# A change to a kernel

A Trainium2 kernel in Tile for eight cores. Each change is traced through the code before it is run; then its result is given, and at the end why.

## The inputs

From the reference program:

~~~python
D_MODEL = 1024
BATCH = 1
SEQ = 256
DEPTH = 1
RET_HEADS = 4
RET_QK_DIM = 64
RET_V_DIM = 128
RET_CHUNK = 128
RET_WIDTH = RET_HEADS * RET_V_DIM
MOBA_HEADS = 8
MOBA_HEAD_DIM = 64
MOBA_WIDTH = MOBA_HEADS * MOBA_HEAD_DIM
MOBA_BLOCK = 256
MOBA_TOPK = 3
MOBA_QBLOCK = 64
REL_BUCKETS = 32
REL_MAX_DIST = 128
D_FF = -(-8 * D_MODEL // (3 * 256)) * 256
MIX_WIDTH = RET_WIDTH + MOBA_WIDTH
IN_COLS = 2 * RET_HEADS * RET_QK_DIM + 2 * RET_WIDTH + 3 * MOBA_WIDTH
EPS = 1e-6
ROPE_BASE = 10000.0
kernel_name = "hybrid_retention_moba_sandwich_block"
_drawn_inputs = setup_float32
def setup_float32(seed: int = 0) -> dict:
    key = jax.random.key(0)
    ks = jax.random.split(key, 12)
    f32 = jnp.float32
    def w(k, shape, fan_in):
        return jax.random.normal(k, shape, f32) * fan_in ** -0.5
    def gain(k):
        return 1.0 + 0.02 * jax.random.normal(k, (DEPTH, D_MODEL), f32)
    return {
        "x": jax.random.normal(ks[0], (BATCH, SEQ, D_MODEL), f32),
        "w_in": w(ks[1], (DEPTH, D_MODEL, IN_COLS), D_MODEL),
        "w_out": w(ks[2], (DEPTH, MIX_WIDTH, D_MODEL), MIX_WIDTH),
        "pre_mix_norm": gain(ks[3]),
        "post_mix_norm": gain(ks[4]),
        "pre_ffn_norm": gain(ks[5]),
        "post_ffn_norm": gain(ks[6]),
        "rel_bias": 0.5 * jax.random.normal(ks[7], (REL_BUCKETS, MOBA_HEADS), f32),
        "w_gate": w(ks[8], (DEPTH, D_MODEL, D_FF), D_MODEL),
        "w_up": w(ks[9], (DEPTH, D_MODEL, D_FF), D_MODEL),
        "w_down": w(ks[10], (DEPTH, D_FF, D_MODEL), D_FF),
    }
def setup_float32(seed=0):
    import zlib
    import numpy as np
    out = dict(_drawn_inputs(seed))
    spreads = {}
    factors = {'post_mix_norm': 3.484, 'pre_ffn_norm': 3.235, 'post_ffn_norm': 4.753}
    for name, (base, spread) in spreads.items():
        noise = np.random.default_rng([zlib.crc32(name.encode()), seed]).standard_normal(out[name].shape)
        drawn = base * np.exp(spread * noise) if base else spread * noise
        out[name] = __import__('jax').numpy.asarray(drawn.astype(out[name].dtype))
    for name, factor in factors.items():
        out[name] = (out[name] * factor).astype(out[name].dtype)
    return out
def setup_inputs():
    return {k: jnp.asarray(v).astype(jnp.bfloat16) for k, v in setup_float32(0).items()}
~~~

## The kernel

This version passes the check below.

~~~python
import math
import numpy as np
import ml_dtypes
import concourse.bass as bass
from concourse import mybir
BF = mybir.dt.bfloat16
F32 = mybir.dt.float32
F32R = mybir.dt.float32r
ACTF = mybir.ActivationFunctionType
ALU = mybir.AluOpType
AX = mybir.AxisListType
ENG = mybir.EngineType
EPS = 1e-6
def input_shard_spec():
    c8 = ("core_a", "core_b", "hbm")
    return {
        "w_gate": (None, None, c8),
        "w_up": (None, None, c8),
        "w_down": (None, c8, None),
    }
def _consts():
    bf = ml_dtypes.bfloat16
    p = np.arange(128)
    half = 32
    inv = 10000.0 ** (-np.arange(half, dtype=np.float64) / half)
    pos = np.arange(256, dtype=np.float64)
    ang = pos[None, :] * inv[:, None]
    c, s = np.cos(ang), np.sin(ang)
    cos = np.concatenate([c, c, c / 8, c / 8], 0)
    sin = np.concatenate([s, -s, s / 8, -s / 8], 0)
    lg = np.log1p(-np.exp(np.linspace(math.log(1 / 32), math.log(1 / 512), 4)))
    ret = np.zeros((4, 128, 512), np.float32)
    for h in range(4):
        dq = np.exp((pos - 128) * lg[h])
        d = np.concatenate([np.tile(dq, (64, 1)), np.tile(1.0 / dq, (64, 1))], 0)
        ret[h] = np.concatenate([cos * d, sin * d], 1)
    n = 255 - np.arange(384)
    nn = np.maximum(n, 0)
    nf = np.maximum(nn, 1).astype(np.float32)
    large = 16 + (np.log(nf / np.float32(16)) / np.float32(math.log(128 / 16)) * np.float32(16)).astype(np.int32)
    large = np.minimum(large, 31)
    buck = np.where(nn < 16, nn, large)
    hot = np.zeros((33, 384), np.float32)
    m = np.arange(384)
    hot[buck, m] = np.where(n >= 0, 1.0, 0.0)
    hot[32, m] = np.where(n >= 0, 0.0, -1e30)
    sel = np.zeros((4, 192), np.float32)
    sel[p // 32, p] = 1.0
    sel[p[0:64] // 32 + 2 * (p[0:64] % 2), 128 + p[0:64]] = 1.0
    return sel.astype(bf), ret.astype(bf), hot.astype(bf)
def kernel(tc, ins, outs):
    nc = tc.nc
    out = outs[0]
    names = ("sel", "ret", "hot")
    C = {k: nc.inline_tensor(a, "c_" + k) for k, a in zip(names, _consts())}
    x = ins["x"][0]
    w_in = ins["w_in"][0]
    w_out = ins["w_out"][0]
    with (
        tc.sbuf_pool(name="sb", bufs=1) as sb,
        tc.tile_pool(name="ps", bufs=1, space=bass.MemoryType.PSUM) as psp,
        tc.manual_schedule(engines={ENG.PE, ENG.Activation, ENG.DVE, ENG.SP}),
    ):
        def S(name, shape, dt=BF):
            return sb.tile(shape, dt, name=name, tag=name)
        def P(name, bank, shape, dt=F32):
            return psp.tile(shape, dt, name=name, tag=f"bank{bank}")
        x_sb = S("x_sb", [128, 2, 1024])
        win = S("win", [128, 8, 384])
        ident = S("ident", [128, 128])
        anti = S("anti", [128, 128])
        bsum = S("bsum", [128, 128], F32)
        big = S("big", [128, 128])
        esel = S("esel", [128, 2, 32])
        sel = S("sel", [4, 192])
        bs16 = S("bs16", [64, 64], F32)
        g2 = S("g2", [64, 256])
        g4 = S("g4", [4, 3, 256])
        rtab = S("rtab", [128, 512])
        swap = S("swap", [128, 128])
        mask = S("mask", [128, 128])
        hot = S("hot", [33, 384])
        rb = S("rb", [33, 8])
        g1r = S("g1r", [8, 128])
        wout = S("wout", [128, 8, 1024])
        wgu = S("wgu", [128, 8, 704])
        wd = S("wd", [128, 3, 1024])
        xs = S("xs", [128, 256])
        gn = S("gn", [128, 2, 256])
        eps = S("eps", [128, 1], F32)
        ones = S("ones", [128, 128])
        identf = S("identf", [128, 128], F32)
        junk = S("junk", [128, 512])
        def act(out, in_, f, **k):
            return nc.scalar.activation(out, in_, f, **k)
        def rsqrt(dst, src, n, tmp):
            act(tmp, src, ACTF.Ln, scale=1.0 / n, bias=eps[0:src.shape[0], :])
            act(dst, tmp, ACTF.Exp, scale=-0.5)
        mm = nc.tensor.matmul
        jp = P("jp", 7, [128, 512])
        def warm(n, cols=256):
            for _ in range(n):
                mm(jp[:, 0:cols], lhsT=junk[:, 0:128], rhs=junk[:, 0:cols], start=True, stop=True)
        nc.vector.memset(rb[:], 1.0)
        xv = x.rearrange("(t p) f -> p t f", p=128)
        wv = w_in.rearrange("(k p) c -> p k c", p=128)
        wo = w_out.rearrange("(r p) n -> p r n", p=128)
        nc.sync.dma_start(out=x_sb[:, 0, :], in_=xv[:, 0, :])
        nc.scalar.dma_start(out=x_sb[:, 1, :], in_=xv[:, 1, :])
        nc.scalar.dma_start(out=g1r[:], in_=ins["pre_mix_norm"].rearrange("o (k p) -> (o k) p", p=128))
        nc.gpsimd.dma_start(out=hot[:], in_=C["hot"][:, :])
        nc.scalar.dma_start(out=rb[0:32, :], in_=ins["rel_bias"][:, :])
        nc.scalar.preload_act_table_set("natural_log_exp_and_others")
        for dst, base, mult, step, cmpop in ((ident, 0, 1, -1, ALU.is_equal), (identf, 0, 1, -1, ALU.is_equal),
                                             (anti, -127, 1, 1, ALU.is_equal), (mask, 0, -1, 1, ALU.is_ge)):
            nc.gpsimd.memset(dst[:], 1.0)
            nc.gpsimd.affine_select(out=dst[:], in_=dst[:], compare_op=cmpop, fill=0.0, base=base,
                                    pattern=[[step, 128]], channel_multiplier=mult)
            if dst is identf:
                nc.gpsimd.dma_start(out=sel[:], in_=C["sel"][:, :])
                for i, nm in enumerate(("post_mix_norm", "pre_ffn_norm", "post_ffn_norm")):
                    nc.gpsimd.dma_start(out=g4[:, i, :], in_=ins[nm].rearrange("o (q f) -> (o q) f", q=4))
        def hit(view, base, pattern):
            nc.gpsimd.affine_select(out=view, in_=view, compare_op=ALU.not_equal, fill=fillv, base=base,
                                    pattern=pattern, channel_multiplier=1)
        nc.gpsimd.memset(bsum[:], 0.0)
        fillv = 1.0 / 1024
        for i in range(4):
            hit(bsum[:].rearrange("p (b c) -> p b c", b=4), -32 * i, [[0, 4], [-1, 32]])
        nc.gpsimd.memset(bs16[:], 0.0)
        for g in range(2):
            for d in range(2):
                hit(bs16[:].rearrange("p (g a z) -> p g a z", g=2, z=2), -32 * g - d, [[0, 2], [-2, 16], [0, 2]])
        nc.gpsimd.memset(big[:], 1e28)
        fillv = 0.0
        hit(big[:], 0, [[-1, 128]])
        nc.gpsimd.memset(esel[:], 0.0)
        fillv = 1.0
        for z in range(2):
            ez = esel[:, z, :].rearrange("p (a z) -> p z a", z=2)[:, z, :]
            for i in range(8):
                hit(ez, -16 * i, [[-1, 16]])
        nc.vector.memset(junk[:], 0.0)
        nc.vector.memset(eps[:], EPS)
        nc.vector.memset(ones[:], 1.0)
        warm(6)
        sw4 = swap[:].rearrange("p (b s c) -> p b s c", b=2, s=2)
        id4 = ident[:].rearrange("p (b s c) -> p b s c", b=2, s=2)
        for i in range(2):
            nc.vector.tensor_copy(sw4[:, :, i, :], id4[:, :, 1 - i, :])
        pid = nc.partition_id()
        j4 = pid % 4
        mixT = S("mixT", [128, 8, 32])
        mf = mixT[:].rearrange("p s f -> p (s f)")
        def own(arm):
            pick = S(f"pick{arm}", [128, 32])
            nc.vector.tensor_copy(pick[:], ident[:, bass.ds(j4 * 32, 32)])
            xsp = P(f"xsp{arm}", 2, [128, 256])
            def go():
                for q in range(4):
                    mm(xsp[32 * q:32 * q + 32, :], lhsT=pick[:], rhs=x_sb[:, arm, 256 * q:256 * q + 256],
                       start=True, stop=True)
                return lambda: nc.vector.tensor_copy(xs[:], xsp[:])
            return go
        def front(arm, mid=None, bve=None):
            def N(s):
                return f"{s}_{arm}"
            ss = S(N("ss"), [128, 2], F32)
            sq = S(N("sq"), [128, 1024])
            lr = S(N("lr"), [128, 2], F32)
            r1 = S(N("r1"), [128, 2], F32)
            warm(5)
            hT = S(N("hT"), [128, 8, 256])
            xt = [P(N(f"xt{i}"), (4, 5, 3, 6)[i], [128, 2, 256], BF) for i in range(4)]
            g1 = S(N("g1"), [128, 8], F32)
            def xT(t, ks):
                for k in ks:
                    nc.tensor.transpose(xt[k // 2][:, k % 2, t * 128:t * 128 + 128],
                                        x_sb[:, t, k * 128:k * 128 + 128], ident[:])
            xT(0, range(8))
            g1p = P(N("g1p"), 2, [128, 8], BF)
            nc.tensor.transpose(g1p[:], g1r[:], ident[0:8, 0:8])
            nc.vector.tensor_copy(g1[:], g1p[:])
            xT(1, range(4))
            if arm == 1:
                mid()
            xT(1, range(4, 8))
            for t in range(2):
                act(sq[:], x_sb[:, t, :], ACTF.Square, accum_out=ss[:, t:t + 1])
            if arm == 1:
                bve()
            for k in (0, 1, 2, 3, 4, 5, 7, 6):
                if k < 6 + arm:
                    nc.vector.tensor_scalar(hT[:, k, :], xt[k // 2][:, k % 2, :], g1[:, k:k + 1], None, ALU.mult)
                else:
                    act(hT[:, k, :], xt[k // 2][:, k % 2, :], ACTF.Copy, scale=g1[:, k:k + 1])
            rsqrt(r1[:], ss[:], 1024, lr[:])
            A = P(N("A"), 0, [128, 256])
            B = P(N("B"), 1, [128, 256])
            V = [P(N(f"V{t}"), 2 * (1 - t), [128, 128]) for t in range(2)] if arm == 0 else P(N("V"), 2, [128, 2, 128])
            rbp = P(N("rbp"), 3, [128, 256])
            rbc = S(N("rbc"), [128, 256], F32)
            oA, oB, oV = (0, 256, 128) if arm == 0 else (0, 128, 256)
            def pA(T, o, kk):
                for k in range(kk, kk + 4):
                    mm(T[:], lhsT=win[:, k, o:o + 128], rhs=hT[:, k, :], start=k == 0, stop=k == 7)
            def pV(kk):
                for k in range(kk, kk + 4):
                    for t in range(2):
                        mm(V[t][:] if arm == 0 else V[:, t, :], lhsT=hT[:, k, t * 128:t * 128 + 128],
                           rhs=win[:, k, oV:oV + 128], start=k == 0 and t * arm == 0, stop=k == 7 and (t == 1 or arm == 0))
            def pR():
                for t in range(2):
                    rt = r1[:, t:t + 1]
                    mm(rbp[:, t * 128:t * 128 + 128],
                       lhsT=bass.AP(tensor=rt.tensor, offset=rt.offset, ap=[rt.ap[0], [0, 128]]),
                       rhs=identf[:], start=True, stop=True)
                act(rbc[:], rbp[:], ACTF.Copy)
            v = S(N("v"), [128, 2, 128])
            def vevac():
                act(v[:, 0, :], V[0][:], ACTF.Copy, scale=r1[:, 0:1])
                nc.vector.tensor_scalar(v[:, 1, :], V[1][:], r1[:, 1:2], None, ALU.mult)
            pA(A, oA, 0)
            if arm == 0:
                pA(A, oA, 4)
                pR()
            else:
                pA(B, oB, 0)
                pA(A, oA, 4)
                pR()
                pA(B, oB, 4)
            return (A, B, V, rbc, v, vevac, r1, lambda: pA(B, oB, 0), lambda: pA(B, oB, 4),
                    lambda: pV(0), lambda: pV(4))
        def gate_wgu():
            nc.vector.memset(wgu[0:1, :, 0:1], 0.0)
            nc.vector.memset(wgu[0:1, :, 384:385], 0.0)
        with tc.If(pid < 4) as cmp:
            for o, c in ((0, 0), (64, 256)):
                nc.sync.dma_start(out=win[:, :, o:o + 64], in_=wv[:, :, bass.ds(j4 * 64 + c, 64)])
            nc.sync.dma_start(out=rtab[:], in_=C["ret"][bass.ds(j4, 1), :, :].rearrange("o p f -> (o p) f"))
            for o, c in ((256, 1024), (128, 512)):
                for kk in (0, 4):
                    nc.sync.dma_start(out=win[:, kk:kk + 4, o:o + 128],
                                      in_=wv[:, kk:kk + 4, bass.ds(j4 * 128 + c, 128)])
            nc.sync.dma_start(out=wout[:, 0, 0:256], in_=wo[:, 0, 0:256])
            A, B, V, rbc, v, vevac, r1, B0, B4, V0, V4 = front(0)
            ab = S("ab", [128, 2, 256])
            for i in range(2):
                nc.vector.tensor_tensor(ab[:, i, :], A[:], rtab[:, i * 256:i * 256 + 256], ALU.mult)
            B0()
            qk = [P(f"qk{i}", 4 + i, [64, 256]) for i in range(2)]
            for i in range(2):
                mm(qk[i][:], lhsT=ident[:, i * 64:i * 64 + 64], rhs=ab[:, 0, :], start=True, stop=False)
            for i in range(2):
                mm(qk[i][:], lhsT=swap[:, i * 64:i * 64 + 64], rhs=ab[:, 1, :], start=False, stop=True)
            B4()
            V0()
            qs = S("qs", [64, 256])
            ks = S("ks", [64, 256])
            nc.vector.tensor_tensor(qs[:], qk[0][:], rbc[0:64, :], ALU.mult)
            act(ks[:], qk[1][:], ACTF.Copy)
            gr = S("gr", [128, 256], F32)
            nc.vector.tensor_tensor(gr[:], B[:], rbc[:], ALU.mult)
            eg = S("eg", [128, 256], F32)
            grc = S("grc", [128, 256], F32)
            nc.vector.tensor_scalar(grc[:], gr[:], -40.0, None, ALU.max)
            std = P("std", 6, [128, 2, 128])
            sto = P("sto", 3, [128, 128])
            mm(std[:, 0, :], lhsT=ks[:, 0:128], rhs=qs[:, 0:128], start=True, stop=False)
            mm(std[:, 1, :], lhsT=ks[:, 128:256], rhs=qs[:, 128:256], start=False, stop=True)
            mm(sto[:], lhsT=ks[:, 0:128], rhs=qs[:, 128:256], start=True, stop=True)
            V4()
            sd = S("sd", [128, 2, 128])
            so = S("so", [128, 128])
            for t in range(2):
                nc.vector.scalar_tensor_tensor(sd[:, t, :], std[:, t, :], r1[:, t:t + 1], mask[:], ALU.mult, ALU.mult)
            act(so[:], sto[:], ACTF.Copy, scale=r1[:, 0:1])
            act(eg[:], grc[:], ACTF.Exp, scale=-1.0)
            vevac()
            act(eg[:], eg[:], ACTF.Ln, bias=1.0)
            orp = [P(f"orp{t}", 4 + t, [128, 128]) for t in range(2)]
            mm(orp[0][:], lhsT=v[:, 0, :], rhs=sd[:, 0, :], start=True, stop=True)
            mm(orp[1][:], lhsT=v[:, 0, :], rhs=so[:], start=True, stop=False)
            mm(orp[1][:], lhsT=v[:, 1, :], rhs=sd[:, 1, :], start=False, stop=True)
            osq = S("osq", [128, 2, 128])
            ssp = [P(f"ssp{t}", 1 + 2 * t, [128, 128]) for t in range(2)]
            og = S("og", [128, 256], F32)
            lro = S("lro", [128, 256], F32)
            rro = S("rro", [128, 256], F32)
            cols = [slice(128 * t, 128 * t + 128) for t in range(2)]
            gox = own(0)
            for t in range(2):
                act(osq[:, t, :], orp[t][:], ACTF.Square)
                mm(ssp[t][:], lhsT=ones[:], rhs=osq[:, t, :], start=True, stop=True)
                nc.vector.tensor_tensor(og[:, cols[t]], gr[:, cols[t]], orp[t][:], ALU.mult)
            gox = gox()
            warm(7)
            act(eg[:], eg[:], ACTF.Exp, scale=-1.0)
            for t in range(2):
                act(lro[:, cols[t]], ssp[t][:], ACTF.Ln, scale=1.0 / 128, bias=eps[:])
            nc.vector.tensor_tensor(og[:], og[:], eg[:], ALU.mult)
            for t in range(2):
                act(rro[:, cols[t]], lro[:, cols[t]], ACTF.Exp, scale=-0.5)
                if t == 1:
                    nc.vector.memset(wout[0:1, 7, 512:513], 0.0)
                nc.vector.tensor_tensor(mf[:, cols[t]], og[:, cols[t]], rro[:, cols[t]], ALU.mult)
            gate_wgu()
            gox()
        with cmp.Else():
            for kk in (0, 4):
                for g in range(2):
                    nc.sync.dma_start(out=win[:, kk:kk + 4, 128 * g:128 * g + 128],
                                      in_=wv[:, kk:kk + 4, bass.ds(j4 * 128 + 1536 + 512 * g, 128)])
            def vload(kk):
                nc.sync.dma_start(out=win[:, kk:kk + 4, 256:384],
                                  in_=wv[:, kk:kk + 4, bass.ds(j4 * 128 + 2560, 128)])
            vload(0)
            vload(4)
            nc.sync.dma_start(out=wout[:, 0, 0:256], in_=wo[:, 0, 0:256])
            bias = S("bias", [128, 2, 256])
            bv = S("bv", [2, 384])
            bvp = P("bvp", 2, [2, 384])
            def mid():
                mm(bvp[:], lhsT=rb[:, bass.ds(j4 * 2, 2)], rhs=hot[:], start=True, stop=True)
            def bve():
                act(bv[:], bvp[:], ACTF.Copy)
                for h in range(2):
                    b = bv[h:h + 1, 0:256]
                    nc.sync.dma_start(out=bias[:, h, :], in_=bass.AP(
                        tensor=b.tensor, offset=b.offset, ap=[b.ap[0], [1, 128], [1, 256]]))
            A, B, V, rbc, v, vevac, r1, B0, B4, V0, V4 = front(1, mid, bve)
            V0()
            mq = S("mq", [128, 256])
            mk = S("mk", [128, 256])
            nc.vector.scalar_tensor_tensor(mq[:], A[:], 0.125, rbc[:], ALU.mult, ALU.mult)
            nc.vector.tensor_tensor(mk[:], B[:], rbc[:], ALU.mult)
            seg = [(h, t) for h in range(2) for t in range(2)]
            sc = [P(f"sc{i}", 3 + i, [128, 128 + 128 * t]) for i, (h, t) in enumerate(seg)]
            for i, (h, t) in enumerate(seg):
                mm(sc[i][:], lhsT=mq[64 * h:64 * h + 64, t * 128:t * 128 + 128],
                   rhs=mk[64 * h:64 * h + 64, 0:128 + 128 * t], start=True, stop=False)
            for i, (h, t) in enumerate(seg):
                mm(sc[i][:], lhsT=anti[:], rhs=bias[:, h, 128 - 128 * t:256], start=False, stop=True)
            V4()
            nmx = S("nmx", [128, 4], F32)
            sm = S("sm", [128, 4], F32)
            rs = S("rs", [128, 4], F32)
            pr = [S(f"pr{i}", [128, 128 + 128 * t]) for i, (h, t) in enumerate(seg)]
            pt = [S(f"pt{i}", [128, 128 + 128 * t]) for i, (h, t) in enumerate(seg)]
            ptp = [P(f"ptp{i}", (0, 1, 3, 4)[i], [128, 128 + 128 * t], BF) for i, (h, t) in enumerate(seg)]
            rsp = P("rsp", 5, [128, 256])
            rsb = S("rsb", [128, 256], F32)
            om = P("om", 6, [128, 256])
            for i in range(4):
                nc.vector.tensor_reduce(nmx[:, i:i + 1], sc[i][:], AX.X, ALU.max, negate=True)
                act(pr[i][:], sc[i][:], ACTF.Exp, bias=nmx[:, i:i + 1], accum_out=sm[:, i:i + 1])
            def trans(i):
                for o in range(0, 128 + 128 * (i % 2), 128):
                    nc.tensor.transpose(ptp[i][:, o:o + 128], pr[i][:, o:o + 128], ident[:])
            def omul(h):
                rows = slice(64 * h, 64 * h + 64)
                a, b = pt[2 * h], pt[2 * h + 1]
                mm(om[rows, 0:128], lhsT=v[:, 0, rows], rhs=a[:], start=True, stop=False)
                mm(om[rows, 128:256], lhsT=v[:, 0, rows], rhs=b[:, 0:128], start=False, stop=False)
                mm(om[rows, 128:256], lhsT=v[:, 1, rows], rhs=b[:, 128:256], start=False, stop=True)
            def ptc(i):
                nc.vector.tensor_copy(pt[i][:], ptp[i][:])
            for i in range(4):
                trans(i)
            ptc(0)
            for t in range(2):
                nc.vector.tensor_scalar(v[:, t, :], V[:, t, :], r1[:, t:t + 1], None, ALU.mult)
            ptc(1)
            ptc(2)
            nc.vector.reciprocal(rs[:], sm[:])
            ptc(3)
            omul(0)
            gox = own(1)
            for t in range(2):
                for h in range(2):
                    rt = rs[:, 2 * h + t:2 * h + t + 1]
                    mm(rsp[64 * h:64 * h + 64, t * 128:t * 128 + 128],
                       lhsT=bass.AP(tensor=rt.tensor, offset=rt.offset, ap=[rt.ap[0], [0, 64]]),
                       rhs=identf[:], start=True, stop=True)
            act(rsb[:], rsp[:], ACTF.Copy)
            act(wout[0:1, 7, 512:513], ident[0:1, 0:1], ACTF.Copy)
            omul(1)
            gox = gox()
            nc.vector.tensor_tensor(mf, om[:], rsb[:], ALU.mult)
            gate_wgu()
            gox()
        def wo_load(a, b):
            nc.sync.dma_start(out=wout[:, a:b, :], in_=wo[:, a:b, :])
        nc.sync.dma_start(out=wout[:, 0, 256:1024], in_=wo[:, 0, 256:1024])
        wo_load(1, 2)
        wo_load(2, 4)
        wo_load(4, 6)
        wo_load(6, 7)
        nc.sync.dma_start(out=wout[:, 7, 0:512], in_=wo[:, 7, 0:512])
        nc.sync.dma_start(out=wout[:, 7, 512:1024], in_=wo[:, 7, 512:1024])
        wgv = ins["w_gate"][0].rearrange("(k two p) c -> two p k c", p=128, two=2)
        wuv = ins["w_up"][0].rearrange("(k two p) c -> two p k c", p=128, two=2)
        for h in range(2):
            n = 4 - h
            nc.sync.dma_start(out=wgu[:, h:h + 2 * n:2, 0:352], in_=wgv[h, :, 0:n, :])
            n = 4 - 2 * h
            nc.sync.dma_start(out=wgu[:, h:h + 2 * n:2, 384:704], in_=wuv[h, :, 0:n, 0:320])
        e1 = S("e1", [128, 8, 32])
        h2s = [S(f"h2s{h}", [128, 128]) for h in range(2)]
        E2 = ((0, 0, 1), (0, 1, 2), (0, 2, 4), (1, 0, 4))
        e2 = [S(f"e2_{i}", [128, 8, 32 * (b - a)]) for i, (h, a, b) in enumerate(E2)]
        E3 = ((0, 0, 96), (0, 96, 192), (0, 192, 256), (1, 0, 72), (1, 72, 144), (1, 144, 208), (1, 208, 256))
        fs = [S(f"fs{i}", [128, 4, b - a]) for i, (t, a, b) in enumerate(E3)]
        e3 = [S(f"e3_{i}", [128, 4, b - a]) for i, (t, a, b) in enumerate(E3)]
        fin = [S(f"fin{t}", [64, 256]) for t in range(2)]
        E4 = ((0, 0), (0, 1), (1, 0), (1, 1))
        e4 = [S(f"e4_{i}", [32, 8, 256]) for i in range(4)]
        st = S("st", [128, 2, 4], F32)
        sq = S("sq", [128, 1], F32R)
        er = S("er", [128, 8, 32], F32)
        ng = 1 + len(E2) + len(E3) + len(E4) + 1
        with tc.collective(replica_groups=[list(range(8))],
                           shared_outs=[e1[:], er[:], *[e[:] for e in e2], *[e[:] for e in e3], *[e[:] for e in e4]], sems=ng) as cc:
            inc = cc.remote_dma_broadcast_einops(e1[:], mixT[:], remote_sem=cc.sems[0],
                                                 rearrange="R p S f -> S p R f")
            cc.wait_inc(cc.sems[0], inc, acquire=[e1[:]])
            nc.scalar.preload_act_table_set("abs_reciprocal_sqrt_and_small")
            gnp = P("gnp", 5, [128, 2, 256])
            g2p = P("g2p", 6, [64, 256])
            mm(gnp[:].rearrange("p a f -> p (a f)"), lhsT=sel[:, 0:128],
               rhs=g4[:, 0:2, :].rearrange("p a f -> p (a f)"), start=True, stop=True)
            mm(g2p[:], lhsT=sel[:, 128:192], rhs=g4[:, 2, :], start=True, stop=True)
            act(gn[:], gnp[:], ACTF.Copy)
            xsq = S("xsq", [128, 256])
            xsg = S("xsg", [128, 256])
            nc.vector.memset(st[:], 0.0)
            nc.vector.memset(st[:, 1, 0:1], 256 * EPS)
            act(xsq[:], xs[:], ACTF.Square, accum_out=st[:, 1, 3:4])
            act(g2[:], g2p[:], ACTF.Copy)
            nc.vector.tensor_tensor(xsg[:], xs[:], gn[:, 1, :], ALU.mult)
            nc.vector.tensor_scalar(st[:, 1, 3:4], st[:, 1, 3:4], 1.0 + 2.0 ** -14, 256 * EPS, ALU.mult, ALU.add)
            warm(4)
            mx = P("mx", 4, [128, 256])
            mg = S("mg", [128, 256], F32)
            j0 = S("j0", [128, 256])
            j1 = S("j1", [128, 256])
            j2 = S("j2", [128, 256])
            for r in range(8):
                for q in range(4):
                    mm(mx[32 * q:32 * q + 32, :], lhsT=e1[:, r, :],
                       rhs=wout[:, r, 256 * q:256 * q + 256], start=r == 0, stop=r == 7)
            mgg = S("mgg", [128, 256])
            hc = [slice(128 * h, 128 * h + 128) for h in range(2)]
            sbd = P("sbd", 2, [128, 1])
            sb4 = P("sb4", 5, [128, 4])
            gnn = S("gnn", [128, 256], F32)
            nc.vector.tensor_tensor(gnn[:], gn[:, 0, :], gn[:, 1, :], ALU.mult)
            xT = [P(f"xT{h}", (6, 3)[h], [128, 128]) for h in range(2)]
            for h in range(2):
                mm(xT[h][:], lhsT=xsg[:, hc[h]], rhs=ident[:], start=True, stop=False)
            with nc.allow_low_precision(reason="partial sums of squares, rounded to 12 bits once"):
                act(j0[:], mx[:], ACTF.Square, accum_out=sq[:])
            dp = P("dp", 1, [128, 128])
            def wide(col):
                return bass.AP(tensor=col.tensor, offset=col.offset, ap=[col.ap[0], [0, 128]])
            mm(dp[:], lhsT=big[:], rhs=ident[:], start=True, stop=False)
            mm(dp[:], lhsT=bsum[:], rhs=wide(st[:, 1, 0:1]), start=False, stop=False)
            mm(dp[:], lhsT=bsum[:].bitcast(F32R), rhs=wide(sq[:]), start=False, stop=True)
            mm(sbd[:], lhsT=bsum[:].bitcast(F32R), rhs=sq[:], start=True, stop=True)
            nc.vector.tensor_tensor(mgg[:], mx[:], gnn[:], ALU.mult)
            rm = S("rm", [128, 1], F32)
            t1 = S("t1", [128, 1], F32)
            en = S("en", [128, 1], F32)
            rf = S("rf", [128, 32], F32)
            rfs = S("rfs", [128, 32], F32)
            x1 = S("x1", [128, 257], F32)
            dd = S("dd", [128, 128])
            u1 = S("u1", [128, 4], F32)
            act(dd[:], dp[:], ACTF.Abs_reciprocal_sqrt)
            act(rm[:], sbd[:], ACTF.Abs_reciprocal_sqrt, bias=eps[:])
            warm(1)
            for h in range(2):
                mm(xT[h][:], lhsT=mgg[:, hc[h]], rhs=dd[:], start=False, stop=True)
            nc.vector.tensor_tensor(mg[:], mx[:], gn[:, 0, :], ALU.mult)
            for h in range(2):
                act(h2s[h][:], xT[h][:], ACTF.Copy)
            nc.vector.tensor_tensor_reduce(out=j2[:], in0=mg[:], in1=xs[:], scale=2.0, scalar=0.0,
                                           op0=ALU.mult, op1=ALU.add, accum_out=st[:, 0, 1:2])
            act(j1[:], mg[:], ACTF.Square, accum_out=st[:, 0, 2:3])
            warm(3)
            for h in (1, 0):
                mm(sb4[:], lhsT=bsum[:], rhs=st[:, h, :], start=h == 1, stop=h == 0)
            nc.vector.memset(wgu[0:1, 7, 0:1], 0.0)
            nc.vector.memset(wgu[0:1, 5::2, 384:385], 0.0)
            nc.vector.memset(wgu[0:1, 0, 352:353], 0.0)
            nc.sync.dma_start(out=wgu[:, 7, 0:352], in_=wgv[1, :, 3, :])
            nc.sync.dma_start(out=wgu[:, 5::2, 384:704], in_=wuv[1, :, 2:4, 0:320])
            nc.sync.dma_start(out=wgu[:, :, 352:384],
                              in_=ins["w_up"][0].rearrange("(k p) c -> p k c", p=128)[:, :, 320:352])
            nc.vector.tensor_copy(u1[:], sb4[:])
            nc.vector.scalar_tensor_tensor(t1[:], u1[:, 2:3], rm[:], u1[:, 1:2], ALU.mult, ALU.add)
            nc.vector.scalar_tensor_tensor(en[:], t1[:], rm[:], u1[:, 3:4], ALU.mult, ALU.add)
            et = en[:, :]
            act(rf[:], bass.AP(tensor=et.tensor, offset=et.offset, ap=[et.ap[0], [0, 32]]), ACTF.Abs_reciprocal_sqrt)
            nc.vector.scalar_tensor_tensor(x1[:, 0:256], mg[:], rm[:], xs[:], ALU.mult, ALU.add)
            for i, (h, a, b) in enumerate(E2):
                inc = cc.remote_dma_broadcast_einops(e2[i][:], h2s[h][:, 32 * a:32 * b], remote_sem=cc.sems[1 + i],
                                                     repeat="R p f -> S p R f")
                cc.wait_inc(cc.sems[1 + i], inc, acquire=[e2[i][:]])
            warm(1)
            ffs = ((0, 128), (128, 128), (256, 96))
            gu = [[P(f"gu{i}{f}", f * 2 + i, [128, 256]) for f in range(2)] for i in range(2)]
            gx = P("gx", 4, [128, 384])
            def ffn(p, q, f, ii=(0, 1)):
                h, a, b = E2[p]
                k = 2 * q + h
                rhs = e2[p][:, :, 32 * (q - a):32 * (q - a) + 32]
                for i in ii:
                    if f < 2:
                        mm(gu[i][f][:], lhsT=wgu[:, k, 384 * i + 128 * f:384 * i + 128 * f + 128], rhs=rhs, start=k == 0, stop=k == 7)
                    elif f == 2:
                        mm(gx[64 * i:64 * i + 64, 0:256], lhsT=wgu[:, k, 384 * i + 256:384 * i + 320], rhs=rhs, start=k == 0, stop=False)
                    else:
                        mm(gx[64 * i:64 * i + 64, 256:384], lhsT=wgu[:, k, 320:384],
                           rhs=rhs[:, 4 * i:4 * i + 4, :], start=False, stop=k == 7)
            for p in range(3):
                for q in range(*E2[p][1:]):
                    ffn(p, q, 0)
                if p == 1:
                    nc.vector.transpose(rfs[:], rf[:])
                    nc.vector.tensor_scalar(x1[:, 256:257], en[:], EPS, None, ALU.mult)
                    nc.vector.memset(wd[0:1, :, 0:1], 0.0)
                    inc = cc.remote_dma_broadcast_einops(er[:], rfs[:], remote_sem=cc.sems[ng - 1], repeat="R p f -> S p R f")
                    cc.wait_inc(cc.sems[ng - 1], inc, acquire=[er[:]])
            x1h = S("x1h", [64, 2, 257], F32)
            nc.sync.dma_start(out=wd[:, 0:2, :],
                              in_=ins["w_down"][0, 0:256, :].rearrange("(k p) c -> p k c", p=128))
            nc.sync.dma_start(out=wd[0:96, 2, :], in_=ins["w_down"][0, 256:352, :])
            for t in range(2):
                for q in range(4):
                    o = 32 * q + 16 * t
                    nc.sync.dma_start(out=x1h[:].rearrange("(g a z) t f -> g z a t f", g=2, z=2)[q % 2, q // 2, :, t, :], in_=x1[o:o + 16, :])
            for i in range(2):
                for q in range(4):
                    ffn(min(q, 2), q, 1, (i,))
            for f in (2, 3):
                for p in range(4):
                    for q in range(*E2[p][1:]):
                        ffn(p, q, f)
            aT = [S(f"aT{f}", [128, 2, 8, 16]) for f in range(3)]
            def glu(f, t):
                def one(dst, g, u, n):
                    nc.vector.tensor_tensor(dst, g.rearrange("p (s t a) -> p s t a", s=n, t=2)[:, :, t, :],
                                            u.rearrange("p (s t a) -> p s t a", s=n, t=2)[:, :, t, :], ALU.mult)
                if f < 2:
                    one(aT[f][:, t], sg[f][:], gu[1][f][:], 8)
                    return
                one(aT[2][0:64, t], sg[2][0:64, 0:256], gx[64:128, 0:256], 8)
                for u in range(2):
                    one(aT[2][64:96, t, 4 * u:4 * u + 4, :], sg[2][64 * u:64 * u + 32, 256:384],
                        gx[32 + 64 * u:64 + 64 * u, 256:384], 4)
            rx = S("rx", [96, 384], F32)
            erf = er[:].rearrange("p r a -> p (r a)")
            nc.vector.tensor_copy(rx[:, 0:256], erf[0:96, :])
            nc.vector.tensor_copy(rx[0:64, 256:384], erf[0:64, 0:128])
            nc.vector.tensor_copy(rx[64:96, 256:384], erf[64:96, 128:256])
            gs = [S(f"gs{f}", [128, 256], F32) for f in range(2)] + [S("gs2", [96, 384], F32)]
            sg = [S(f"sg{f}", [128, 256], F32) for f in range(2)] + [S("sg2", [96, 384], F32)]
            def gate(f):
                g, r = (gu[0][f][:], erf) if f < 2 else (gx[0:96, :], rx[:])
                nc.vector.tensor_tensor(gs[f][:], g, r, ALU.mult)
                act(sg[f][:], gs[f][:], ACTF.Silu)
            for i in range(2):
                for f in range(2):
                    for q in range(4):
                        ffn(3, q, f, (i,))
            gate(2)
            gate(0)
            glu(2, 0)
            gate(1)
            for f, t in ((0, 0), (0, 1), (1, 0), (2, 1), (1, 1)):
                glu(f, t)
            nc.scalar.preload_act_table_set("abs_reciprocal_sqrt_and_small")
            fp = [P(f"fp{i}", (6, 5, 0, 4, 1, 2, 3)[i], [128, 4, b - a]) for i, (t, a, b) in enumerate(E3)]
            def dn(i, f):
                t, a, b = E3[i]
                m = ffs[f][1]
                mm(fp[i][:], lhsT=aT[f][0:m, t].rearrange("p s a -> p (s a)"),
                   rhs=wd[0:m, f, :].rearrange("p (q s) -> p q s", q=4)[:, :, a:b], start=f == 2, stop=f == 1)
            def e3send(i):
                sm3 = cc.sems[1 + len(E2) + i]
                inc = cc.remote_dma_broadcast_einops(e3[i][:], fs[i][:], remote_sem=sm3,
                                                     rearrange="R (S a) q f -> S (R a) q f", sizes={"a": 16})
                cc.wait_inc(sm3, inc, acquire=[e3[i][:]])
            for i, f in ((0, 2), (1, 2), (2, 2), (0, 0), (1, 0), (2, 0), (0, 1), (1, 1), (2, 1)):
                dn(i, f)
            for i in range(7):
                if i > 2:
                    for f in (2, 0, 1):
                        dn(i, f)
                if i in (1, 4, 6):
                    act(fs[i][:], fp[i][:], ACTF.Copy)
                else:
                    nc.vector.tensor_copy(fs[i][:], fp[i][:])
                e3send(i)
            FO = ((0, 0, 96, (0,)), (0, 96, 256, (1, 2)), (1, 0, 72, (3,)), (1, 72, 144, (4,)), (1, 144, 256, (5, 6)))
            fo = [P(f"fo{k}", (7, 0, 6, 2, 5)[k], [64, b - a]) for k, (t, a, b, ii) in enumerate(FO)]
            fg = S("fg", [64, 2, 256], F32)
            so4 = S("so4", [64, 8], F32R)
            ro = S("ro", [64, 2], F32)
            fb = [P(f"fb{t}", (4, 1)[t], [64, 1]) for t in range(2)]
            def fsum(k):
                t, a, b, ii = FO[k]
                for i in ii:
                    c, d = E3[i][1:]
                    for q in range(4):
                        g, z = q % 2, q // 2
                        mm(fo[k][32 * g:32 * g + 32, c - a:d - a], lhsT=esel[:, z, :], rhs=e3[i][:, q, :],
                           start=z == 0 and i == ii[0], stop=z == 1 and i == ii[-1])
            def fsq(k):
                t, a, b, ii = FO[k]
                j3 = S(f"j3{k}", [64, b - a])
                with nc.allow_low_precision(reason="partial sums of squares, rounded to 12 bits once"):
                    act(j3[:], fo[k][:], ACTF.Square, accum_out=so4[:, k:k + 1])
            def fgain(k):
                t, a, b, ii = FO[k]
                nc.vector.tensor_tensor(fg[:, t, a:b], fo[k][:], g2[:, a:b], ALU.mult)
            def fbs(t, kk):
                for k in kk:
                    mm(fb[t][:], lhsT=bs16[:].bitcast(F32R), rhs=so4[:, k:k + 1], start=k == kk[0], stop=k == kk[-1])
            def root(t):
                act(ro[:, t:t + 1], fb[t][:], ACTF.Abs_reciprocal_sqrt, bias=x1h[:, t, 256:257])
            def final(t):
                nc.vector.scalar_tensor_tensor(fin[t][:], fg[:, t, :], ro[:, t:t + 1], x1h[:, t, 0:256], ALU.mult, ALU.add)
                for v in range(2):
                    i = 2 * t + v
                    sm4 = cc.sems[ng - 5 + i]
                    inc = cc.remote_dma_broadcast_einops(e4[i][:], fin[t][32 * v:32 * v + 32, :],
                                                         remote_sem=sm4, repeat="R p f -> S p R f")
                    cc.wait_inc(sm4, inc, acquire=[e4[i][:]])
            for k in range(4):
                fsum(k)
            for k in range(4):
                fsq(k)
                fgain(k)
            fbs(0, (0, 1))
            root(0)
            final(0)
            fsum(4)
            fsq(4)
            fgain(4)
            fbs(1, (2, 3, 4))
            root(1)
            final(1)
        for i, (t, v) in enumerate(E4):
            (nc.scalar if (t, v) == (0, 1) else nc.sync).dma_start(
                out=out[0].rearrange("(r t a) (z v f) -> t v (a z) r f", r=8, t=2, v=2, z=2)[t, v], in_=e4[i][:])
~~~

## The check

Each version is built for the chip and then run in the instruction-level simulator with its race detector on. The run must end, and the outputs must be finite and agree with the reference within bounds. A version can fail by a data race, a semaphore race, a deadlock, NaN or inf, wrong values, a read of memory that it has not written, or a refusal by the build. The simulator fills memory that was never written with NaN and refuses most reads of bytes that still belong to an earlier tile. Tile gives a tile its slot at its first write; tiles of one tag take their slots in the order in which the code first writes them, while other ready work may be reordered; a deadlock over slots is found when the kernel is built.

## Change 1, to the kernel above

~~~diff
--- before.py
+++ after.py
@@ -536,10 +536,12 @@
             nc.sync.dma_start(out=wd[:, 0:2, :],
                               in_=ins["w_down"][0, 0:256, :].rearrange("(k p) c -> p k c", p=128))
             nc.sync.dma_start(out=wd[0:96, 2, :], in_=ins["w_down"][0, 256:352, :])
-            for t in range(2):
-                for q in range(4):
+            hv = x1h[:].rearrange("(g a z) t f -> g z a t f", g=2, z=2)
+            for t in range(2):
+                for q in range(3):
                     o = 32 * q + 16 * t
-                    nc.sync.dma_start(out=x1h[:].rearrange("(g a z) t f -> g z a t f", g=2, z=2)[q % 2, q // 2, :, t, :], in_=x1[o:o + 16, :])
+                    nc.sync.dma_start(out=hv[q % 2, q // 2, :, t, :], in_=x1[o:o + 16, :])
+            nc.sync.dma_start(out=hv[1, 1].rearrange("a t f -> t a f"), in_=x1[96:128, :])
             for i in range(2):
                 for q in range(4):
                     ffn(min(q, 2), q, 1, (i,))
~~~

### Trace

1. The diff, in order.
 - `hv = x1h[:].rearrange("(g a z) t f -> g z a t f", g=2, z=2)` only names the view that the loop used inline.
 - `for q in range(3)` replaces `range(4)`: the two SP DMAs with q=3 (t=0 and t=1) go.
 - One new SP DMA: out `hv[1, 1].rearrange("a t f -> t a f")`, in `x1[96:128, :]`.
 - Buffers are `x1` [128, 257] and `x1h` [64, 2, 257], both fp32. No pool tag, PSUM bank or explicit semaphore changes, and there is no allocation, so no space sum is needed.

2. The view. A row of `x1h` holds 2·257 = 514 elements, 2056 bytes. Row number is 32g + 2a + z with a in 0..15. `hv` therefore has steps g: 32 rows, z: 1 row, a: 2 rows (1028 elements in flat counting), t: 257, f: 1. Naming the view changes no address.

3. The kept loop.
 - First trip t=0, q=0: o=0, `hv[0, 0, :, 0, :]` is rows 0, 2, ..., 30 from `x1[0:16]`.
 - Middle trip t=0, q=2: o=64, `hv[0, 1, :, 0, :]` is rows 1, 3, ..., 31.
 - Last trip t=1, q=2: o=80, the same odd rows at t=1, from `x1[80:96]`.
 In each, the integer indices drop g, z and t, so dim 0 left is `a`, which steps partitions by two, and the rest is a contiguous run of 257. These are well formed.

4. Do the kept trips and the new DMA name every row? q=0 gives even rows 0..30, q=1 even rows 32..62, q=2 odd rows 1..31. Left over are odd rows 33..63, g=1, z=1, for both t. `hv[1, 1]` starts at row 33 and names exactly those, so the intended coverage is complete with no overlap.

5. Does the element order match? The old q=3 trips sent `x1[96+a]` to (row 33+2a, t=0) and `x1[112+a]` to (row 33+2a, t=1). The source now walks partition 96 + 16t + a in order, and the destination walks t, then a, then f. 2·16·257 = 8224 elements against 32·257 = 8224. By flat counting each value has its old target.

6. Are the differing shapes, [32, 257] against [2, 16, 257], a fault in themselves? The passing code sends a [1, 128, 256] source into `bias[:, h, :]`, of shape [128, 256], so equal counts under different ranks are accepted on that DMA. The shape suspicion alone does not settle the verdict.

7. Is the new destination legal for SBUF? After `"a t f -> t a f"` its pairs are [257, 2], [1028, 16], [1, 257]. The leading dim is t, half a row of one partition and not a whole partition step. The partition move sits in dim 1. The Trainium skill's DMA page says the partition of an SBUF-side pattern comes from dim 0 alone, with later steps applied inside that partition's row; it adds that the compiler refuses a plain transposed form, while other such patterns build and mis-address. Here dim 0 is not a partition dim at all, which is close to that transposed form. No printed line shows which check fires.

8. If it is nevertheless built, what happens? From row 33, steps of 1028 elements inside a row of 514 leave the tensor at a=1 already: 4112 bytes against 2056. At a=15 the offset is 61,680 bytes, in bytes of other tiles. Rows 35, 37, ..., 63 of `x1h` would then have no writer, since step 4 shows that no kept trip reaches them. `root(0)` reads `bias=x1h[:, t, 256:257]` over all 64 rows, and `final` reads `x1h[:, t, 0:256]`. Both would meet unwritten bytes. So the pattern fails under either treatment, unless it is addressed flat.

9. The source side. `x1[96:128, :]` has partitions in dim 0, 32 rows of 257. Columns 0..255 are written by `scalar_tensor_tensor(x1[:, 0:256], ...)` and column 256 by `tensor_scalar(x1[:, 256:257], en[:], EPS, ...)` in the `p == 1` branch; both are traced earlier, and Tile derives the wait. The source closes.

10. Queue and waits. Seven SP DMAs stand where eight stood. No hand-written wait counts them, and no `cc.sems` entry belongs to them; `ng` is untouched. The semaphores are Tile's own, so no wait is left short. The neighbouring `wd` loads write other tiles. Deadlock and semaphore suspicions close.

11. Forecast. Coverage, order, source and waits are sound; the one fault is the destination whose leading dim is not a partition step. A refusal of that operand comes before any run, and so ranks first. Next is stray writing with unwritten rows read in `root`. Flat treatment, which would pass, remains a smaller possibility. The expected result is that the build refuses the DMA's access pattern.

Verdict before the run: the build refuses it (chance of passing: 24 in 100).

### Result

The version was refused by the build.

~~~text
ValueError: I-782: neuron-cc cannot compile the DMA traced at kernel.py:605. Its destination access pattern on x1h_773 is [[257, 2], [1028, 16], [1, 257]] ([step, count] in elements, after Bass reshaped it to match the other side), starting at element 16962. Dim 0 has a step of 257, but dim 0 on SB visits partitions, which are 514 elements apart in this tensor. To stay inside one partition, make that partition dim 0 with a count of 1 and put the steps in later dims, for example tile[p : p + 1, :].rearrange("o (a b) -> o a b", b=...). To visit several partitions, step a multiple of 514 elements, or issue one DMA for each step of dim 0.
~~~

## Why change 1 failed

Another version passed the same check. Against the failing version:

~~~diff
--- before.py
+++ after.py
@@ -392,8 +392,7 @@
         def wo_load(a, b):
             nc.sync.dma_start(out=wout[:, a:b, :], in_=wo[:, a:b, :])
         nc.sync.dma_start(out=wout[:, 0, 256:1024], in_=wo[:, 0, 256:1024])
-        wo_load(1, 2)
-        wo_load(2, 4)
+        wo_load(1, 4)
         wo_load(4, 6)
         wo_load(6, 7)
         nc.sync.dma_start(out=wout[:, 7, 0:512], in_=wo[:, 7, 0:512])
@@ -536,12 +535,10 @@
             nc.sync.dma_start(out=wd[:, 0:2, :],
                               in_=ins["w_down"][0, 0:256, :].rearrange("(k p) c -> p k c", p=128))
             nc.sync.dma_start(out=wd[0:96, 2, :], in_=ins["w_down"][0, 256:352, :])
-            hv = x1h[:].rearrange("(g a z) t f -> g z a t f", g=2, z=2)
-            for t in range(2):
-                for q in range(3):
+            for t in range(2):
+                for q in range(4):
                     o = 32 * q + 16 * t
-                    nc.sync.dma_start(out=hv[q % 2, q // 2, :, t, :], in_=x1[o:o + 16, :])
-            nc.sync.dma_start(out=hv[1, 1].rearrange("a t f -> t a f"), in_=x1[96:128, :])
+                    nc.sync.dma_start(out=x1h[:].rearrange("(g a z) t f -> g z a t f", g=2, z=2)[q % 2, q // 2, :, t, :], in_=x1[o:o + 16, :])
             for i in range(2):
                 for q in range(4):
                     ffn(min(q, 2), q, 1, (i,))
~~~

The fault is the destination in `nc.sync.dma_start(out=hv[1, 1].rearrange("a t f -> t a f"), in_=x1[96:128, :])`. A row of `x1h` [64, 2, 257] holds 2·257 = 514 elements. `hv[1, 1]` begins at row 32 + 1 = 33, element 33·514 = 16962, and its `a` dim steps two rows, 1028 elements. The rearrange puts `t` first, so the pairs become [257, 2], [1028, 16], [1, 257], exactly as the message prints them.

The deciding rule, stated in the message and by the Trainium skill's DMA page, is that dim 0 of an SBUF operand visits partitions. A step of 257 is half a row, not a multiple of 514, while the real partition walk sits in dim 1. Element count and order were right (2·16·257 = 32·257 = 8224), but that does not make the operand legal.

The repair restores `for q in range(4)` with one DMA per `q` and `t`. Each destination then leads with `a`, [1028, 16] then [1, 257], and 1028 = 2·514 steps whole partitions. This cures the fault, since the pattern itself changes. The diff's other change, `wo_load(1, 4)` for `wo_load(1, 2)` and `wo_load(2, 4)`, loads the same slices of `wout` and has no part in the refusal. The shared loop lines were safe because the index `t` was fixed.

On a chip. The build refuses this version, so no program exists and nothing reaches a chip.

The trace in hindsight. Step 7 decided it: it wrote out the pairs and saw that the leading dim is `t`, "half a row of one partition and not a whole partition step". The message settles the doubt it left open, which check fires. It also closes the flat-addressing escape that step 8 kept. The stray writes and unwritten rows of step 8 were a conditional second consequence of the same line, not run; the passing version writes the odd rows 33 to 63 with its q=3 trips, so it does not have them.

To carry over. When several SBUF-side DMAs are merged by a rearrange, write out the [step, count] pairs and check that dim 0 steps a whole multiple of the tile's row; matching counts and element order are not enough.
